# A change to a kernel

A Trainium2 kernel in Tile. Each change is traced through the code before it is run; then its result is given, and at the end why.

## The inputs

From the reference program:

~~~python
D_MODEL = 1024
BATCH = 1
SEQ = 128
DEPTH = 2
DEC_BATCH = 1
DEC_SEQ = 512
PAST_LEN = 128
GRID_W = 64
Q_BLOCK = 128
HEAD_DIM = 64
GA_HEADS = 8
GA_KV_HEADS = 2
NA_HEADS = 8
NA_WIN_ROWS = 8
NA_WIN_COLS = 16
SSM_WIDTH = 512
SSM_GROUP_CH = 16
SSM_GROUPS = SSM_WIDTH // SSM_GROUP_CH
SSM_STATE = 64
D_FF = 2816
N_BRANCH = 3
ROPE_THETA = 10000.0
EPS = 1e-6
STEP_MIN = 1e-3
STEP_MAX = 1e-1
GA_Q_W = GA_HEADS * HEAD_DIM
GA_KV_W = GA_KV_HEADS * HEAD_DIM
NA_W = NA_HEADS * HEAD_DIM
IN_SPLITS = (GA_Q_W, GA_KV_W, GA_KV_W, SSM_WIDTH, NA_W, NA_W, NA_W, N_BRANCH * D_MODEL)
IN_WIDTH = GA_Q_W + 2 * GA_KV_W + SSM_WIDTH + 3 * NA_W + N_BRANCH * D_MODEL
kernel_name = 'hybrid_flow_trunk_step'
~~~

The reference program's inputs, by name, type and shape:

~~~text
x_prompt: float32 [1, 128, 1024]
x_sample: float32 [1, 512, 1024]
c: float32 [1, 1024]
cache_ga_k: float32 [1, 2, 128, 2, 64]
cache_ga_v: float32 [1, 2, 128, 2, 64]
cache_na_k: float32 [1, 2, 128, 8, 64]
cache_na_v: float32 [1, 2, 128, 8, 64]
state_ssm_re: float32 [1, 2, 2, 32, 64]
state_ssm_im: float32 [1, 2, 2, 32, 64]
c_ctx: float32 [1024]
w_mod: float32 [2, 1024, 6144]
b_mod: float32 [2, 6144]
norm_g: float32 [2, 4, 1024]
w_in: float32 [2, 1024, 5888]
qk_norm_g: float32 [2, 2, 64]
na_rpb: float32 [2, 8, 15, 31]
ssm_lam_re: float32 [2, 2, 32, 64]
ssm_lam_im: float32 [2, 2, 32, 64]
ssm_log_step: float32 [2, 2, 32]
ssm_b_re: float32 [2, 2, 32, 64, 16]
ssm_b_im: float32 [2, 2, 32, 64, 16]
ssm_c_re: float32 [2, 2, 32, 16, 64]
ssm_c_im: float32 [2, 2, 32, 16, 64]
ssm_d: float32 [2, 512]
w_glu: float32 [2, 512, 512]
w_br_a: float32 [2, 512, 1024]
w_br_b: float32 [2, 512, 1024]
w_br_c: float32 [2, 512, 1024]
w_out: float32 [2, 1024, 1024]
w_up: float32 [2, 1024, 5632]
conv_w: float32 [2, 3, 5632]
conv_b: float32 [2, 5632]
w_down: float32 [2, 2816, 1024]
~~~

## The kernel

This version passes the check below. Parts that the changes do not touch are left out, as marked.

~~~python
from contextlib import ExitStack
import numpy as np
import concourse.bass as bass
import concourse.tile as tile
from concourse import mybir
from concourse.masks import make_identity
F = mybir.dt.float32
R = mybir.dt.float32r
I32 = mybir.dt.int32
ALU = mybir.AluOpType
AF = mybir.ActivationFunctionType
AX = mybir.AxisListType
NL = 2
D = 1024
NT = 640
HA = 384
EPS = 1e-6
NFF = 22
CP = 643
MAGIC = 12582912.0
INV_2PI = 0.15915494309189535
PI_C1 = 6.28125
PI_C2 = 0.0019350051879882812
PI_C3 = 3.019916050561733e-07
HALF_PI = 1.5707963267948966
PI_MAX = 3.1415925
RSQ_C = float(2.0 ** -64.5 / 2.0886)
HALVES = ((0, HA), (HA, NT - HA))
B_LRE, B_LIM, B_LST, B_H0, B_SD, B_CW, B_CB, B_BM, B_NG, NBLOB = (
    0, 64, 128, 192, 256, 260, 392, 436, 484, 516)
AHEAD = (14, 12)
EARLY = (4, 2)
HALF_U = (0, 4)
HALF_UP = 5
KEEP = {8: 7, NFF: 3}
GROUPS = {8: ((0, 1), (2,), (3, 4)), NFF: ((0, 1, 2), (3, 4))}
ORDER = {8: (range(8), range(1, 8), (1, 2, 7, 6, 5, 4, 3, 0)), NFF: (range(NFF), range(NFF - 1, -1, -1))}
NCH = NL * (134 + sum(k - n for k, n in KEEP.items()))
class Trunk:
    def __init__(self, tc, A, O):
        self.tc, self.nc, self.A, self.O = tc, tc.nc, A, O
        self.held, self.place = {}, {}
        self.keys, self.kept = [], {}
    def top(self):
        return self.tc.high_priority()
    def run_all(self, gen):
        for _ in gen:
            pass
    def weave(self, gen, bg, rate):
        due = 0.0
        for _ in gen:
            due += rate
            while due >= 1.0:
                next(bg, None)
                due -= 1.0
            yield
        yield from bg
    def ps(self):
        self.n_ps += 1
        if self.n_ps % 3 == 0 and not self.apart:
            return self.m1()
        return self.p_mm.tile([128, 512], F, tag="mm", name="mm", bufs=2)
    def m1(self):
        return self.p_m1.tile([128, 512], F, tag="m1", name="m1")
    def tq(self):
        return self.p_tq.tile([128, 512], F, tag="tq", name="tq")
    def px(self):
        return self.p_mx.tile([128, 512], F, tag="mx", name="mx")
    def tp(self, name="tp"):
        return self.p_tp.tile([128, 512], F, tag="tp", name=name)
    def tt(self, out, a, b, op):
        return self.nc.vector.tensor_tensor(out=out, in0=a, in1=b, op=op)
    def mul(self, out, a, b):
        self.tt(out, a, b, ALU.mult)
    def add(self, out, a, b):
        self.tt(out, a, b, ALU.add)
    def sub(self, out, a, b):
        return self.tt(out, a, b, ALU.subtract)
    def ts(self, out, a, s1, op0, s2=None, op1=None):
        if op1 is None:
            self.nc.vector.tensor_scalar(out=out, in0=a, scalar1=s1, scalar2=None, op0=op0)
        else:
            self.nc.vector.tensor_scalar(out=out, in0=a, scalar1=s1, scalar2=s2, op0=op0, op1=op1)
    def stt(self, out, a, s, b, op0, op1):
        self.nc.vector.scalar_tensor_tensor(out=out, in0=a, scalar=s, in1=b, op0=op0, op1=op1)
    def cpy(self, out, a):
        self.nc.vector.tensor_copy(out=out, in_=a)
    def act(self, out, a, func=AF.Copy, scale=None, bias=None, accum=None):
        kw = {}
        if scale is not None:
            kw["scale"] = scale
        if bias is not None:
            kw["bias"] = bias
        if accum is not None:
            kw["accum_out"] = accum
        return self.nc.scalar.activation(out=out, in_=a, func=func, **kw)
    def memset(self, out, value):
        self.nc.vector.memset(out, value)
    def dma(self, out, in_):
        return self.nc.sync.dma_start(out=out, in_=in_)
    def st(self, shape, tag):
        return self.p_st.tile(shape, F, tag=tag, name=tag)
    def split(self, hi, lo, src, scale=None):
        if scale is None:
            return self.act(hi, src), self.sub(lo, src, hi.bitcast(F))
        else:
            self.act(hi, src, scale=scale)
            self.stt(lo, src, scale, hi.bitcast(F), ALU.mult, ALU.subtract)
    def rsqrt(self, ss, n, count, tag):
        ms, y, t = (self.st([128, n], f"rs{x}{tag}") for x in "myt")
        self.ts(ms, ss, 1.0 / count, ALU.mult, EPS, ALU.add)
        self.nc.vector.tensor_scalar(
            out=t.bitcast(I32), in0=ms.bitcast(I32), scalar1=1, scalar2=0x7FFFFFFF,
            op0=ALU.logical_shift_right, op1=ALU.bitwise_xor)
        self.ts(y, t, RSQ_C, ALU.mult)
        for _ in range(3):
            self.stt(t, y, -0.5, y, ALU.mult, ALU.mult)
            self.mul(t, t, ms)
            self.stt(y, t, 1.5, y, ALU.add, ALU.mult)
        return y
    def ws_init(self):
        self.third = None
        self.n_load = self.n_prep = self.n_use = 0
        self.raw_t, self.hl_t = {}, {}
    def ws_load(self, upto):
        while self.n_load < min(upto, NCH):
            if self.n_load in self.hl_t:
                self.n_load += 1
                continue
            pool = self.p_raw
            if self.third is not None and self.n_load % 3 == 2:
                pool = self.third
            t = pool.tile([128, 1024], F, tag="raw", name="raw")
            self.last_ws = self.dma(t, self.A["wst"][self.n_load])
            self.raw_t[self.n_load] = t
            self.n_load += 1
    def ws_prep(self, upto):
        while self.n_prep < min(upto, NCH):
            i = self.n_prep
            self.ws_load(i + 1)
            if i not in self.hl_t:
                if i in self.place:
                    hi, lo = self.place.pop(i)
                else:
                    hi = self.p_hi.tile([128, 1024], R, tag="hi", name="hi")
                    lo = self.p_lo.tile([128, 1024], R, tag="lo", name="lo")
# ... lines 147 to 153 left out
    def ws_early(self, first, n, pool):
        for i in range(first, first + n):
            raw = self.p_raw.tile([128, 1024], F, tag="raw", name="raw")
            self.dma(raw, self.A["wst"][i])
            self.hl_t[i] = [pool.tile([128, 1024], R, tag=f"{x}{i % 2}", name=f"e{x}") for x in ("hi", "lo")]
            self.split(*self.hl_t[i], raw)
    def ws_next(self, *key):
        i = self.n_use
        self.keys.append(key)
        with self.top():
            self.ws_prep(i + 3)
            self.ws_load(i + 5)
        self.n_use += 1
        return self.hl_t.pop(i)
    def w_view(self, K, *key):
        return [t.rearrange("p (k c) -> p k c", k=K) for t in self.ws_next(*key)]
    def w_pair(self, *key):
        t2 = [t.rearrange("p (j k c) -> p j k c", j=2, k=4) for t in self.ws_next(*key)]
        return [[t[:, j] for t in t2] for j in range(2)]
    def mm(self, out, lhsT, rhs, start, stop):
        return self.nc.tensor.matmul(out=out, lhsT=lhsT, rhs=rhs, start=start, stop=stop)
    def transpose(self, out, in_):
        return self.nc.tensor.transpose(out, in_, self.ident)
    def fm_half(self, out, w, a, K, c, n):
        wh, wl = w
        for k in range(K):
            ah, al = (x[:, c:c + n] for x in a(k))
            self.mm(out, wh[:, k, :], ah, k == 0, False)
            self.mm(out, wh[:, k, :], al, False, False)
            self.last_mm = self.mm(out, wl[:, k, :], ah, False, k == K - 1)
    def fm_quarters(self, items):
        banks = (self.ps(), self.ps(), self.ps(), self.tq())
        W = [self.w_view(8, *key) for key, _ in items]
# ... lines 187 to 203 left out
        for i, hf in order:
# ... lines 205 to 251 left out
    def extra(self):
        es = self.es_x = ExitStack()
        self.p_mx = self.pool(es, "mx", 2, space=bass.MemoryType.PSUM)
        self.p_tq = self.pool(es, "tq", space=bass.MemoryType.PSUM)
        self.p_m1 = self.pool(es, "m1", space=bass.MemoryType.PSUM)
        self.apart = False
    def pool(self, es, name, bufs=1, **kw):
        return es.enter_context(self.tc.tile_pool(name=name, bufs=bufs, **kw))
    def scratch(self):
        return self.p_d.tile([128, 1024], F, tag="scratch", name="scratch")
    def slot_m(self, dt=F):
        return self.p_s.tile([128, 8, NT], dt, tag="m", name="m")
    def slot_a(self, shape, dt=F):
        return self.p_s.tile(shape, dt, tag="a", name="a")
    def slot_v(self):
        return self.p_s.tile([128, 6, NT], F, tag="v", name="v")
    def alloc_h(self):
        self.h = [self.p_h.tile([128, 8, NT], R, tag=f"h{i}", name="h") for i in range(2)]
    def setup(self):
        nc, A, c = self.nc, self.A, self.p_c
        dt = lambda shape, name: self.p_d.tile(shape, F, name=name)
# ... lines 273 to 283 left out
        cc = c.tile([128, 16], F, name="cc")
        self.dma(cc, A["cc"])
        self.sgn = c.tile([128, 1], F, name="sgn")
        self.dmask = c.tile([128, 16], F, name="dmask")
        self.ident = c.tile([128, 128], F, name="ident")
# ... lines 289 to 291 left out
        self.scv = c.tile([128, 8, 32], F, name="scv")
# ... lines 293 to 297 left out
        with ExitStack() as es:
# ... lines 299 to 301 left out
            def load(i):
                vec, half = i % 2, i // 2
                t = pool.tile([128, 8, 512], F, tag="wm", name="wm", bufs=3)
                src = A["wmod"][0, vec].rearrange("k p c -> p k c")
                for k in (0, 4):
                    self.first = self.dma(t[:, k:k + 4], src[:, k:k + 4, half * 512:half * 512 + 512])
                wm.append(t)
# ... lines 309 to 326 left out
            def unit(i):
                acc = accs[i] = self.px()
                for k in range(8):
                    for q in range(4):
                        self.mm(acc[32 * q:32 * q + 32, 0:128], self.scv[:, k, :],
                                wm[i][:, k, q * 128:q * 128 + 128], k == 0, k == 7)
            def columns(i):
                self.mod_columns(0, i % 2, accs[i], 128, slice(4 * (i // 2), 4 * (i // 2) + 4), pool)
# ... lines 335 to 385 left out
    def load_blob(self, l):
        t = self.p_c.tile([128, NBLOB], F, tag=f"blob{l}", name=f"blob{l}")
        self.dma(t, self.A["blob"][l])
        self.blob[l] = t
        self.modc[l] = self.p_c.tile([128, 6, 2, 8], F, tag=f"modc{l}", name=f"modc{l}")
    def mod_columns(self, l, vec, acc, n, kb, pool):
        sb = pool.tile([128, 128], F, tag="ad", name="adsb")
        self.act(sb, acc[:, :n])
        self.transpose(acc[:, 256:384], sb)
        self.mod_store(l, vec, acc, n, kb)
    def mod_store(self, l, vec, acc, n, kb):
        nb = n // 128
        src = acc[:, 256:256 + n].rearrange("p (b q r) -> p b q r", b=nb, r=32)[:, :, :, 0:2]
        dst = self.modc[l][:, vec, :, kb].rearrange("p s (q b) -> p b q s", b=nb)
        col = lambda c0: (self.blob[l][:, c0:c0 + 8][:, kb].rearrange("p (q b) -> p b q", b=nb)
                          .unsqueeze(3).to_broadcast([128, nb, 4, 2]))
        self.add(dst, src, col(B_BM + vec * 8))
        if vec in (1, 4):
            self.ts(dst, dst, 1.0, ALU.add)
            self.mul(dst, dst, col(B_NG + 8 * (0 if vec == 1 else 2)))
    def adaln(self, todo, pool, bank, size, bufs):
        groups = [(l, v, list(range(k, min(k + size, 8)))) for l, v in todo for k in range(0, 8, size)]
        chunks = iter([(l, v, k) for l, v in todo for k in range(8)])
        raws = []
        def load():
            i = next(chunks, None)
            if i is not None:
                raws.append(pool.tile([128, 1024], F, tag="ar", name="ar", bufs=bufs))
                self.dma(raws[-1], self.A["wmod"][i])
        for _ in range(bufs - size):
            load()
        for l, v, ks in groups:
            for _ in ks:
                load()
                yield
            ts = [(k, raws.pop(0)) for k in ks]
            acc = bank()
            with self.top(), ExitStack() as es:
                es.enter_context(self.tc.issue_after(self.last_mm.ins))
                for i, (k, t) in enumerate(ts[-1:] + ts[:-1]):
                    for q in range(4):
                        x = self.mm(acc[32 * q:32 * q + 32, 0:256], self.scv[:, k, :], t[:, q * 256:q * 256 + 256],
                                    i == 0, i == len(ks) - 1)
                    if i == 0:
                        es.enter_context(self.tc.issue_after(x.ins))
                if ks[0] == 0:
                    part = pool.tile([128, 256], F, tag="ap", name="ap")
                    self.act(part, acc[:, 0:256])
                else:
                    self.add(part, part, acc[:, 0:256])
            if ks[-1] < 7:
                continue
            if v in (2, 5):
                gb = pool.tile([128, 1024], F, tag="ar", name="gb", bufs=bufs)[:, 0:512].rearrange("p (j c) -> p j c", j=2)
                self.dma(gb, self.A["gb"][l, v // 3])
                self.add(part, part, gb[:, 0])
                self.mul(part, part, gb[:, 1])
                for s in range(2):
                    self.dma(self.ggd[l][v // 3][s].rearrange("o (q c) -> (o q) c", q=4), part[s::32, :])
                continue
            for c in (0, 128):
                self.transpose(acc[:, 256 + c:384 + c], part[:, c:c + 128])
            self.mod_store(l, v, acc, 256, slice(0, 8))
    def norm_in(self, t, xt, xn, rs, l, which):
# ... lines 450 to 452 left out
        h32 = self.p_t.tile([128, 8, 128], F, tag="h32", name="h32", bufs=2)
# ... lines 454 to 468 left out
    def tails(self, outs, xt, nxt):
        n, cp = len(outs), {}
        ss = self.st([128, 3, 2], "ss1")
        with self.top():
            for i, (t, o) in enumerate(outs.items()):
                cp[t] = self.p_t.tile([128, D], F, tag="cp", name="cp", bufs=3)
                for hf in range(2):
                    c = slice(hf * 512, hf * 512 + 512)
                    junk = self.p_t.tile([128, 512], F, tag="jk", name="jk")
# ... lines 478 to 496 left out
    def tok_down(self, name, l, K, src, tiles, outs, order, last):
        parts, order = {}, list(order)
        def tiles_of(k):
            return (0, 1, 2) if K == 8 and k == 0 and tiles == (0, 1) else tiles
        def prep(i):
            if i < len(order):
                k = order[i]
                ts = tiles_of(k)
                c0, n = ts[0] * 128, len(ts) * 128
                hi = self.p_sp.tile([128, HA], R, tag="sph", name="sph")
                lo = self.p_sp.tile([128, HA], R, tag="spl", name="spl")
                s, sc = src(k, c0, n)
                self.split(hi[:, :n], lo[:, :n], s, sc)
                parts[k] = hi, lo
        def flags(t):
            self.n_mm[t] = self.n_mm.get(t, 0) + 1
            return self.n_mm[t] == 1, self.n_mm[t] == K
# ... lines 514 to 551 left out
    def out_phase(self, name, K, src, l, which, nxt):
        if which == 0:
            room = [self.slot_a([128, 5, 1024], R), self.p_s.tile([128, 3, 1024], R, tag="v", name="keep")]
# ... lines 555 to 566 left out
        with ExitStack() as es:
            self.p_t = self.pool(es, "tail", side="right")
            self.gg = [self.p_t.tile([128, D], F, tag=f"gg{s}", name="gg") for s in range(2)]
# ... lines 570 to 573 left out
            for tiles, order in zip(GROUPS[K], ORDER[K]):
# ... lines 575 to 582 left out
                xt = {t: self.p_t.tile([128, D], F, tag="x", name="xt", bufs=3) for t in tiles}
# ... lines 584 to 598 left out
    def mixer(self, l):
        with ExitStack() as ey:
            p_y = self.pool(ey, "y")
            with ExitStack() as ek, ExitStack() as ec:
                p_z = self.pool(ek, "z")
                zt = p_z.tile([128, 5, NT], F, tag="zt", name="zt")
                va = p_z.tile([128, 6, 128], F, tag="va", name="va")
                HS = self.slot_a([128, 82, 2, 32])
                U = self.slot_v().rearrange("p a (b c) -> p a b c", c=80) if l else self.U0
# ... lines 608 to 616 left out
                p_k = self.pool(ek, "kst")
                p_q = self.pool(ek, "ga")
                with ExitStack() as eb:
                    p_b = self.pool(eb, "s5b", side="right")
                    with self.top():
                        self.s5_scan(l, p_z, HS)
                    self.dma(self.O["ssm"][l], HS[:, 16].rearrange("p r g -> p (r g)"))
                    zq, zkv = self.zqkv(l, zt, va)
                    self.run_all(zq)
                    self.run_all(zkv)
                    self.gqa_prep(l, p_k, p_y, zt)
                    self.apart = True
                    self.es_x.close()
                    p_sc = self.pool(ec, "sc", 2, space=bass.MemoryType.PSUM)
                    gqa = self.gqa(p_q, p_sc, zt, va)
                    if l == 0:
                        p_mod = self.pool(ec, "mod")
                        gqa = self.weave(gqa, self.adaln([(0, v) for v in (2, 3, 4, 5)], p_mod, self.tp, 3, 3), 1.6)
                    self.run_all(gqa)
                    self.M = self.slot_m()
                    gates = self.gates(l, p_q)
                    for _ in range(AHEAD[l]):
                        next(gates)
                    for _ in self.s5_out(l, p_b, HS):
                        next(gates, None)
                with ExitStack() as eg:
                    G = self.glu(l, self.pool(eg, "gelu", side="right"))
# ... lines 644 to 647 left out
            with ExitStack() as en:
                p_na = self.pool(en, "na")
                self.VN = self.p_s.tile([128, 6, 512], F, tag="v", name="vn")
# ... lines 651 to 653 left out
    def dense_gqa(self, l, G):
        yield from self.br(l, 1, lambda k: (G[:, 0, k], G[:, 1, k]))
        self.Ga = self.slot_a([128, 8, NT])
        for j in range(8):
            self.dma(self.Ga[:, j], self.gd[0][j])
    def gates(self, l, pool):
        items = []
        for b, js in ((1, range(8)), (0, range(8)), (2, range(EARLY[l]))):
            for j in js:
                def evac(half, ps, c, n, b=b, j=j):
                    if b == 1:
                        self.act(self.M[:, j, c:c + n], ps, AF.Tanh, scale=0.5)
                        return
                    t = pool.tile([128, n], F, tag=f"gst{half}", name="gst")
                    self.act(t, ps, AF.Tanh, scale=0.5)
                    self.dma(self.gd[b][j][:, c:c + n], t)
                items.append((("gate", l, b, j), evac))
        return self.fm_run(items)
    def mix_out(self, l):
        M = self.M
        self.out_phase("w_out", 8, lambda k, c, n: (M[:, k, c:c + n], 0.5), l, 0, (l, 1))
    def zu(self, l, U):
        items = self.zu_items(l, U)
        if l == 0:
            yield from self.zu0
            items = items[2:]
        yield from self.fm_run(items, HALF_U[l])
    def zu_items(self, l, U):
        items = []
        for j in range(4):
            def evac(half, ps, c, n, j=j):
                u = U[:, j]
                self.act(u[:, :, c // 8:(c + n) // 8].rearrange("p t c -> p c t"),
                         ps.rearrange("p (c t) -> p c t", t=8))
                if half == 1:
                    self.dma(self.ud[j].rearrange("t p c -> p t c"), u)
            items.append((("zu", l, j), evac))
        return items
    def zqkv(self, l, zt, va):
        def copy(t, dst, src):
            if t % 2:
                self.cpy(dst, src)
            else:
                self.act(dst, src)
        def ev_q(t, o):
            copy(t, zt[:, t, 0:512], o)
        def ev_kv(t, o):
            self.act(zt[:, t, 512:640], o[:, 0:128])
            copy(t, va[:, t], o[:, 128:256])
            if t == 0:
                self.dma(self.O["ga_v"][l], va[:, 0])
        self.dma(va[:, 5], self.A["cva"][l])
        return self.tm_run("zq", l, 2, 512, ev_q), self.tm_run("zkv", l, 4, 256, ev_kv)
    def nv(self, l, VN):
        def evac(t, o):
            self.act(VN[:, t], o)
            if t == 0:
                self.dma(self.O["na_v"][l], VN[:, 0])
        self.dma(VN[:, 5], self.A["cvn"][l])
        return self.tm_run("nv", l, 2, 512, evac)
    def gate(self, l, b, dst, js=range(8)):
        items = []
        for j in js:
            def evac(half, ps, c, n, j=j):
                self.act(dst[:, j, c:c + n], ps, AF.Tanh, scale=0.5)
            items.append((("gate", l, b, j), evac))
        return self.fm_run(items)
    def br(self, l, b, y, G=None):
        M = self.M
        for jj in range(4):
            w2 = self.w_pair("br", l, b, jj)
            for j in range(2 * jj, 2 * jj + 2):
                for c, n in HALVES:
# ... lines 727 to 729 left out
                    with self.top():
                        if G is None:
                            self.stt(m, m, 1.0, ps[:, :n], ALU.add, ALU.mult)
                        else:
                            g = G[:, j, c:c + n]
                            self.stt(g, g, 1.0, ps[:, :n], ALU.add, ALU.mult)
                            self.add(m, m, g)
                yield
    def scores(self, out, q, k, klo, qv, kv):
        self.mm(out, qv(q), kv(k), True, False)
        self.mm(out, qv(q), kv(klo), False, True)
    def transpose_P(self, parts, pool, npt):
        pt = []
        for g in range(0, len(parts), 4):
            n = len(parts[g:g + 4])
            tp = self.tp("PT")
            for i, x in enumerate(parts[g:g + 4]):
                self.transpose(tp[:, i * 128:i * 128 + 128], x)
            sb = pool.tile([128, 512], F, tag="PT", name="PT", bufs=npt)
            self.act(sb[:, :n * 128], tp[:, :n * 128])
            pt.extend(sb[:, i * 128:i * 128 + 128] for i in range(n))
        return pt
    def softmax(self, P, src, nk):
        m, sm, r = (self.st([128, 2], x) for x in ("mx", "sm", "rc"))
        for hh in range(2):
            c = slice(hh, hh + 1)
            wide = len(src[hh].shape) == 3
            self.nc.vector.tensor_reduce(out=m[:, c], in_=src[hh], axis=AX.XY if wide else AX.X, op=ALU.max, negate=True)
            o = P[:, hh, :nk]
            self.act(o.rearrange("p (b c) -> p b c", b=2) if wide else o, src[hh], AF.Exp, bias=m[:, c],
                     accum=sm[:, c])
            self.nc.vector.reciprocal(out=r[:, c], in_=sm[:, c])
            self.ts(P[:, hh, :nk], P[:, hh, :nk], r[:, c], ALU.mult)
    def pv(self, o, units, v):
        with ExitStack() as es:
            first = True
            for u in range(len(units) - 1, -1, -1):
                tiles, pt = units[u]
                n = len(tiles)
                for i in range(n - 1, -1, -1):
                    for hh in range(2):
                        x = self.mm(o[hh * 64:hh * 64 + 64, u * 128:u * 128 + 128], v(tiles[i], hh), pt[2 * i + hh],
                                    i == n - 1, i == 0)
                    if first:
                        es.enter_context(self.tc.issue_after(x.ins))
                        first = False
        self.last_mm = x
    def gqa(self, pool, p_sc, zt, va):
        for p in range(4):
            q = self.stack(pool, zt, p)
            for t in (1, 2, 3, 4, 0):
                self.gqa_unit(pool, p_sc, p, t, q, va)
                yield
    def gqa_prep(self, l, pool, p_y, zt):
        nc, A = self.nc, self.A
        tab = p_y.tile([128, 5, 512], F, tag="y1", name="ropes")
        jk = tab[:, 3:5].rearrange("p a b -> p (a b)")[:, 0:NT]
        rope = tab[:, 0].rearrange("p (s t d) -> p s t d", s=2, t=4)
        GC, GS = (tab[:, i].rearrange("p (t q d) -> p t q d", t=4, q=2) for i in (1, 2))
        self.dma(tab[:, 0], A["rope"].rearrange("p s t d -> p (s t d)"))
        g = tab[:, 4, 256:384].rearrange("p (a d) -> p a d", a=2)
        ck2 = tab[:, 4, 0:256].rearrange("p (a k) -> p a k", a=2)
        self.dma(g.rearrange("p a d -> p (a d)"), A["qkg"][l].to_broadcast([128, 128]))
        kst = self.kst = pool.tile([128, 4, 768], R, tag="kst", name="kst")
        gsw = g.rearrange("p q (a f n) -> p q a f n", a=2, f=2)[:, :, :, ::-1, :]
        for q in range(2):
            self.mul(GC[:, :, q, :], rope[:, 0], g[:, q:q + 1, :].to_broadcast([128, 4, 64]))
            for t in range(4):
                self.mul(GS[:, t, q, :].rearrange("p (a f n) -> p a f n", a=2, f=2),
                         rope[:, 1, t].rearrange("p (a f n) -> p a f n", a=2, f=2), gsw[:, q])
        ss = self.st([128, 5, 10], "ssq")
        for t in range(5):
            self.act(jk, zt[:, t], AF.Square)
            nc.vector.tensor_reduce(out=ss[:, t, :], in_=jk.rearrange("p (h d) -> p h d", d=64), axis=AX.X, op=ALU.add)
        rs = self.rsqrt(ss.rearrange("p t h -> p (t h)"), 50, 64, "q").rearrange("p (t h) -> p t h", t=5)
        for t in range(5):
            z3 = zt[:, t].rearrange("p (h d) -> p h d", d=64)
            self.mul(z3, z3, rs[:, t, :].unsqueeze(2).to_broadcast([128, 10, 64]))
            for q, h0, nh in ((0, 0, 8), (1, 8, 2)):
                zz = z3[:, h0:h0 + nh]
                if t == 0:
                    self.mul(zz, zz, g[:, q:q + 1, :].to_broadcast([128, nh, 64]))
                else:
                    j3 = jk.rearrange("p (h d) -> p h d", d=64)[:, :nh]
                    v5 = lambda x: x.rearrange("p h (a f n) -> p h a f n", a=2, f=2)
                    gs = GS[:, t - 1, q, :].rearrange("p (a f n) -> p a f n", a=2, f=2)
                    self.mul(v5(j3), v5(zz)[:, :, :, ::-1, :], gs.unsqueeze(1).to_broadcast([128, nh, 2, 2, 16]))
                    self.mul(zz, zz, GC[:, t - 1, q:q + 1, :].to_broadcast([128, nh, 64]))
                    self.add(zz, zz, j3)
            if t == 0:
                self.dma(self.O["ga_k"][l], zt[:, 0, 512:640])
        b = self.transposed(zt, 512, self.tq)
        for kv in range(2):
            for o in (0, 64):
                self.dma(ck2[o:o + 64, kv], A["ckt"][l][kv * 64:kv * 64 + 64])
        for b, c, n in b:
            for kv in range(2):
                r = slice(kv * 64, kv * 64 + 64)
                for o in (0, 64):
                    hi, lo = (kst[o:o + 64, i + kv, c:c + n] for i in (0, 2))
                    self.act(hi, b[r, :n])
                    self.sub(lo, b[r, :n], hi.bitcast(F))
        hi, lo = (kst[:, i:i + 2, 640:768] for i in (0, 2))
        self.act(hi, ck2)
        self.sub(lo, ck2, hi.bitcast(F))
        self.ya = p_y.tile([128, 4, NT], F, tag="y1", name="ya")
    def transposed(self, zt, c0, bank):
        b = []
        for ts in ((0, 1, 2, 3), (4,)):
            b.append(bank())
            for t in ts:
                self.transpose(b[-1][:, (t % 4) * 128:(t % 4 + 1) * 128], zt[:, t, c0:c0 + 128])
        return (b[0], 0, 512), (b[1], 512, 128)
    def stack(self, pool, zt, p):
        q = pool.tile([128, 2, NT], R, tag="qst", name="qst")
        r0 = 64 * (p // 2)
        for b, c, n in self.transposed(zt, p * 128, self.tp):
            for hh in range(2):
                r = slice(hh * 64, hh * 64 + 64)
                hi, lo = slice(r0, r0 + 64), slice(64 - r0, 128 - r0)
                self.act(q[hi, hh, c:c + n], b[r, :n], scale=0.125)
                self.stt(q[lo, hh, c:c + n], b[r, :n], 0.125, q[hi, hh, c:c + n].bitcast(F), ALU.mult, ALU.subtract)
        return q
    def gqa_unit(self, pool, p_sc, p, t, q, va):
        kv = p // 2
        k, klo = self.kst[:, kv], self.kst[:, 2 + kv]
        nk = 640 if t else 128
        qv = lambda x: x[:, t * 128:t * 128 + 128]
        sc = []
        for hh in range(2):
            sc.append(p_sc.tile([128, 1024], F, tag="sc", name="sc"))
            for a, c0, n in ((0, 128, 320), (512, 448, 320)) if t else ((0, 0, 128),):
                self.scores(sc[hh][:, a:a + n], q[:, hh], k, klo, qv, lambda x: x[:, c0:c0 + n])
        P = pool.tile([128, 2, 640], F, tag="P", name="P", bufs=2)
        self.softmax(P, [x.rearrange("p (b c) -> p b c", b=2)[:, :, :320] if t else x[:, :128] for x in sc], nk)
        pt = self.transpose_P([P[:, hh, kt * 128:kt * 128 + 128] for kt in range(nk // 128) for hh in range(2)], pool, 3)
        o = self.tp("y")
        self.pv(o, [([1, 2, 3, 4, 5] if t else [0], pt)], lambda vt, hh: va[:, vt, kv * 64:kv * 64 + 64])
        c = t * 128
        self.act(self.ya[:, p, c:c + 128], o[:, 0:128])
    def neighbourhood(self, l, p_na, p_y, Ga):
        ops = self.na_operands(0, p_na)
        self.nmask = p_na.tile([128, 2, 256], F, tag="nmask", name="nmask")
        self.dma(self.nmask, self.A["nmask"])
        yield from self.na_proj(l, 0, ops)
        ya = self.na_parts(1, p_na)
        for p in range(4):
            self.split(*ya(p), self.ya[:, p])
        yc = p_y.tile([128, 4, NT], F, tag="y1", name="yc")
        self.na_pair(p_na, yc, 0, ops)
        yield from self.br(l, 0, ya, Ga)
        Gc = self.slot_a([128, 8, NT])
        late = list(range(EARLY[l], 8))
        for j in range(EARLY[l]):
            self.dma(Gc[:, j], self.gd[2][j])
        for p, js in ((1, ()), (2, late[:2]), (3, late[2:])):
            ops = self.na_operands(p, p_na)
            yield from self.na_proj(l, p, ops)
            self.na_pair(p_na, yc, p, ops)
            yield from self.gate(l, 2, Gc, js)
        ycr = self.na_parts(0, p_na)
        for p in range(4):
            self.split(*ycr(p), yc[:, p])
        yield from self.br(l, 2, ycr, Gc)
    def na_pair(self, pool, yc, p, ops):
        q, kk, bias, _, _ = ops
        due = []
        for b in (4, 0, 1, 2, 3):
            nk = 128 if b == 4 else 384
            qc = 0 if b == 4 else 192 + 128 * b
            qv = lambda x: x[:, qc:qc + 128]
            def kv(x):
                if b == 3:
                    return x[:, 128:896].rearrange("p (u v) -> p u v", v=128)[:, 0::2, :]
                c0 = (128, 256, 512, 0, 0)[b]
                return x[:, c0:c0 + nk]
            P = pool.tile([128, 2, 384], F, tag="P", name="Pn", bufs=2)
            for hh in range(2):
                sc = self.tq() if (5 * hh + b) % 3 == 0 else self.px()
                self.scores(sc[:, 0:nk], q[hh], kk[:, hh], kk[:, 2 + hh], qv, kv)
                cc = 0 if b == 4 else 128 if b % 2 else 256
                if b < 4:
                    bb = bias[:, hh, 1 if b == 3 else 0, :].rearrange("p (r g c) -> p g r c", r=8, g=4)
                    for c0, g0, ng in ((0, 0, 2), (256, 2, 2)) if b % 2 else ((0, 0, 4),):
                        v = lambda x: x[:, c0:c0 + 64 * ng].rearrange("p (g r c) -> p g r c", g=ng, r=8)
                        self.add(v(P[:, hh]), v(sc), bb[:, g0:g0 + ng])
                self.act(P[:, hh, cc:cc + 128], sc[:, cc:cc + 128])
            self.softmax(P, [P[:, hh, :nk] for hh in range(2)], nk)
            n = nk // 128
            pt = self.transpose_P([P[:, hh, i * 128:i * 128 + 128] for i in range(n) for hh in range(2)], pool, 5)
            tiles = ([1, 2, 5], [2, 5, 3], [3, 4, 5], [1, 5, 4], [0])[b]
            due.append((b, tiles, pt))
            if len(due) < 2 and b != 3:
                continue
            o = self.tp("y")
            self.pv(o, [x[1:] for x in due], lambda vt, hh: self.VN[:, vt, (2 * p + hh) * 64:(2 * p + hh) * 64 + 64])
            y = yc[:, p]
            for i, (b2, _, _) in enumerate(due):
                c = slice(i * 128, i * 128 + 128)
                if b2 == 3:
                    self.act(y[:, 576:640], o[:, i * 128:i * 128 + 64])
                    self.act(y[:, 128:192], o[:, i * 128 + 64:i * 128 + 128])
                else:
                    q0 = 0 if b2 == 4 else 192 + 128 * b2
                    self.act(y[:, q0:q0 + 128], o[:, c])
            due = []
    def na_bias(self, l):
        rp = self.A["rpbp"]
        td = self.scratch().rearrange("p c -> (p c)")[0:122880].rearrange("(q h k) -> q h k", h=8, k=480)
        for q0, n, o in ((0, 8, 8), (8, 8, -16), (16, 16, 0)):
            src = bass.AP(tensor=rp.tensor, offset=rp[l].offset + 23 + o, ap=[[64, 120], [-1, n], [1, 32]])
            self.dma(td[q0:q0 + n].rearrange("q h (d k) -> (h d) q k", k=32), src)
        for kind in range(2):
            for part in range(2):
                q0 = 16 + part * 8 if kind == 0 else 8 - part * 8
                t8 = td[q0:q0 + 8, :, 224:480]
                src = bass.AP(tensor=t8.tensor, offset=t8.offset, ap=[[480, 64], [-32, 8], [1, 256]])
                self.dma(self.bx[kind][part * 64:part * 64 + 64].rearrange("(r q) h k -> (q h) r k", r=8), src)
    def na_tiles(self, i, pool, dt=R):
        return (pool.tile([128, 4992], R, tag=f"set{i}", name="set"),
                pool.tile([128, 1408], dt, tag=f"sf{i}", name="sf"))
    def na_operands(self, p, pool):
        t, f = self.na_tiles(p % 2, pool, F)
        kk = t[:, 0:3584].rearrange("p (i c) -> p i c", i=4)
        q = [t[:, 3584 + i * 704:4288 + i * 704] for i in range(2)]
        ck2 = f[:, 1024:1280].rearrange("p (h k) -> p h k", h=2)
        return q, kk, f[:, 0:1024].rearrange("p (h i k) -> p h i k", h=2, i=2), ck2, f[:, 1280:1408]
    def na_parts(self, i, pool):
        t, f = (x[:, :n].rearrange("p (i k c) -> p i k c", i=2, c=NT)
                for x, n in zip(self.na_tiles(i, pool), (3840, 1280)))
        return lambda k: [t[:, i, k] if k < 3 else f[:, i, 0] for i in range(2)]
    def na_proj(self, l, p, ops):
        q, kk, bias, ck2, kc = ops
        for hh in range(2):
            for o in (0, 64):
                self.dma(ck2[o:o + 64, hh], self.A["cknt"][l, p][hh * 64:hh * 64 + 64])
        for kind in range(2):
            self.dma(bias[:, :, kind, :], self.bx[kind][:, 2 * p:2 * p + 2, :])
        def evac_q(half, ps, c, n):
            for hh in range(2):
                r, o = slice(hh * 64, hh * 64 + 64), slice(64 - hh * 64, 128 - hh * 64)
                for s, w, d in ((0, n, c), (128, 64, NT))[:2 - half]:
                    src, hi = ps[r, s:s + w], q[hh][r, d:d + w]
                    self.act(hi, src, scale=0.125)
                    self.stt(q[hh][o, d:d + w], src, 0.125, hi.bitcast(F), ALU.mult, ALU.subtract)
        def evac_k(half, ps, c, n):
            c += 128 * half
            for hh in range(2):
# ... lines 978 to 992 left out
    def s5_params(self, l, pool):
        nc, blob = self.nc, self.blob[l]
        lre, lim, lst = (blob[:, o:o + 64] for o in (B_LRE, B_LIM, B_LST))
        tmp = pool.tile([128, 11, 64], F, tag="tmp", name="s5t")
# ... lines 997 to 1001 left out
        PW = pool.tile([128, 2, 9, 64], F, tag="PW", name="PW")
# ... lines 1003 to 1017 left out
        W = pool.tile([128, 4, 64], F, tag="W", name="W")
# ... lines 1019 to 1041 left out
        A8 = self.p_c.tile([128, 3, 32], F, tag=f"A8{l}", name="A8")
# ... lines 1043 to 1047 left out
    def s5_bbar(self, sp, blk, pool):
        W = self.w4.rearrange("p i (d g) -> p i d g", d=2)
        wv = lambda i: W[:, i, :, blk * 8:blk * 8 + 8].unsqueeze(3).to_broadcast([128, 2, 8, 16])
        x = pool.tile([128, 2, 8, 16], F, tag="bx", name="bx")
        out = []
        for n, (a, b, op) in enumerate(((0, 3, ALU.add), (2, 1, ALU.subtract))):
            o = pool.tile([128, 2, 8, 16], F, tag=f"bS{n}", name="bS")
            self.mul(o, wv(a), sp[:, n])
            self.mul(x, wv(b), sp[:, 1 - n])
            self.tt(o, o, x, op)
            out.append(o)
        return out
    def pw_view(self, ri, d, g0, n, ks):
        v = self.pw[:, ri, ks, d * 32 + g0:d * 32 + g0 + n].rearrange("p k g -> p g k")
        return v.unsqueeze(3).to_broadcast(list(v.shape) + [16])
    def s5_bases(self, l):
# ... lines 1064 to 1067 left out
        for blk in range(4):
            sps.append(pool.tile([128, 2, 2, 8, 16], F, tag="s5p", name="s5p", bufs=2))
# ... lines 1070 to 1073 left out
        for blk in range(4):
            sp = sps[blk]
            bS, bSp = self.s5_bbar(sp, blk, pool)
            bz = pool.tile([128, 2, 4, 2, 32], F, tag=f"bz{blk}", name="bz")
# ... lines 1078 to 1082 left out
            for d in range(2):
                for hf in range(2):
# ... lines 1085 to 1089 left out
                    BT = pool.tile([128, 512], F, tag="BT", name="BT", bufs=2)
# ... lines 1091 to 1093 left out
    def s5_product(self, pool, blk, d, hf, n, ks, r, im, room=None):
        gs = slice(hf * 4, hf * 4 + 4)
        t2 = pool.tile([128, 4, 9, 16], F, tag="pr2", name="pr2")[:, :, 0:n]
        o = (room or pool).tile([128, 4, 9, 16], F, tag="pr", name="pr", bufs=2)[:, :, 0:n]
        bc = lambda x: x[:, d, gs].unsqueeze(2).to_broadcast([128, 4, n, 16])
        self.mul(o, self.pw_view(0, d, blk * 8 + hf * 4, 4, ks), bc(r))
        self.mul(t2, self.pw_view(1, d, blk * 8 + hf * 4, 4, ks), bc(im))
        self.add(o, o, t2)
        return o
    def s5_taps(self, l, bank, room):
        pool = self.p_s5
        for blk in range(4):
            sp = pool.tile([128, 2, 2, 8, 16], F, tag="s5p", name="s5p", bufs=2)
            self.dma(sp.rearrange("p a d g h -> p (a d g h)"), self.A["s5p"][l, blk][:, 512:1024])
            cS = pool.tile([128, 2, 2, 8, 16], F, tag="cS", name="cS")
# ... lines 1109 to 1111 left out
            for d in range(2):
                for hf in range(2):
                    ks = slice(0, 9) if d == 0 else slice(8, None, -1)
                    CL = self.s5_product(pool, blk, d, hf, 9, ks, cS[:, 0], cS[:, 1], d and room).rearrange("p g k h -> p g (k h)")
# ... lines 1116 to 1128 left out
            Kc = pool.tile([128, 15, 16], F, tag="Kc", name="Kc")
# ... lines 1130 to 1138 left out
    def s5_pre(self, l, es, bank):
        self.p_s5 = self.pool(es, "s5pre", side="right")
        room = self.pool(es, "taps", side="right")
        yield from self.s5_bases(l)
        yield from self.s5_taps(l, bank, room)
    def u_load(self, U, blk, g0=0, n=8):
        src = self.ud[blk].rearrange("t (h g) c -> (t h) g c", g=8)
        self.dma(U, src[:, g0:g0 + n])
        return U
    def s5_sums(self, l, us, HS):
        self.memset(HS[:, 0], 0.0)
        self.cpy(HS[:, 17].rearrange("p r g -> p (r g)"), self.blob[l][:, B_H0:B_H0 + 64])
        bts = self.p_s.tile([128, 10, 4, 128], F, tag="m", name="bts")
        for i in range(0, 16, 2):
            blk, d = i // 4, i // 2 % 2
            if i % 4 == 0:
                U = self.u_load(us[:, 4 + blk % 2], blk)
            E = []
# ... lines 1157 to 1182 left out
    def s5_scan(self, l, pool, HS):
        a8 = self.a8[l]
        for s in range(64):
            n = 2 if s < 16 else 1
            cur, nxt = (HS[:, s + o::17][:, :2] if n == 2 else HS[:, s + 17 + o:s + 18 + o] for o in (0, 1))
            x, y = (pool.tile([128, 2, 2, 32], F, tag="sx", name="sx", bufs=2)[:, :n] for _ in range(2))
            self.mul(x, cur, a8[:, 0].unsqueeze(1).unsqueeze(1).to_broadcast([128, n, 2, 32]))
            self.mul(y, cur[:, :, ::-1], a8[:, 1:3].unsqueeze(1).to_broadcast([128, n, 2, 32]))
            self.add(nxt, nxt, x)
            self.add(nxt, nxt, y)
    def s5_states(self, blk, hf, pool, HS):
        HK = pool.tile([128, 2, 2, 2, 80], F, tag="HK", name="HK", bufs=2)
        for d in range(2):
            g0 = d * 16 + blk * 4 + hf * 2
            for par in range(2):
                for ri in range(2):
                    hv = HS[par * 64:par * 64 + 64, :, ri, g0:g0 + 2].rearrange("p s g -> p g s")
                    dst = HK[ri * 64:ri * 64 + 64, d, :, par]
                    dl = dst[:, :, 16:80].rearrange("p a (g r) -> p a g r", g=8)
                    lat = hv[:, :, 17:81].rearrange("p a (r g) -> p a g r", r=8)
                    if d == 0:
                        self.act(dst[:, :, 0:16], hv[:, :, 0:16])
                        self.act(dl, lat)
                    else:
                        self.act(dst[:, :, 0:16], hv[:, :, 15::-1])
                        self.act(dl, lat[:, :, ::-1, ::-1])
        return HK
    def s5_out(self, l, pool, HS):
        ring = self.slot_v().rearrange("p a b -> p (a b)")
        for blk in range(4):
            md = self.md[blk].rearrange("t h g c -> (t h) g c")
            dst = self.yd[blk].rearrange("t (h g) c -> (t h) g c", g=8)
            for hf in range(2):
                CL = [ring[:, 1152 * hf + 576 * d:1152 * hf + 576 * d + 576] for d in range(2)]
                for d in range(2):
                    self.dma(CL[d], self.cd[blk][d][:, hf])
                CL = [x.rearrange("p (g c) -> p g c", g=4) for x in CL]
                Mt = ring[:, 2304 + 512 * hf:2816 + 512 * hf].rearrange("p (g c) -> p g c", g=4)
                self.dma(Mt, md[:, hf * 4:hf * 4 + 4])
                U = self.u_load(pool.tile([128, 4, 80], F, tag="U", name="U", bufs=2), blk, hf * 4, 4)
                HK = self.s5_states(blk, hf, pool, HS)
                ps = self.ps()
                for g in range(4):
# ... lines 1226 to 1229 left out
                ys = pool.tile([128, 320], F, tag="ys", name="ys", bufs=2)
                q = pool.tile([128, 320], F, tag="ys", name="q", bufs=2)
                self.act(ys, ps[:, 0:320])
                self.act(q, ys, AF.Square)
                self.ts(q, q, 0.044715, ALU.mult, 1.0, ALU.add)
                self.mul(q, q, ys)
                self.act(q, q, AF.Tanh, scale=0.7978845608028654)
                self.stt(ys, q, 1.0, ys, ALU.add, ALU.mult)
                self.dma(dst[:, hf * 4:hf * 4 + 4], ys.rearrange("p (g c) -> p g c", g=4))
                yield
    def natural(self, y, c=0, n=NT):
        return y.rearrange("p (t c) -> p c t", t=8)[:, c // 8:(c + n) // 8]
    def glu(self, l, pool):
        yp = self.slot_v()[:, 0:4]
        G = self.slot_a([128, 2, 4, NT], R)
        ct = lambda x: x.rearrange("p (c t) -> p c t", t=8)
        for j in range(4):
            self.dma(yp[:, j].rearrange("p (t c) -> p t c", t=8), self.yd[j].rearrange("t p c -> p t c"))
# ... lines 1248 to 1251 left out
        for c, n in HALVES:
            for j in range(4):
                ps = self.ps()
                with self.top():
                    self.fm_half(ps[:, :n], w[j], lambda k: (G[:, 0, k], G[:, 1, k]), 4, c, n)
                    th = pool.tile([128, HA], F, tag="th", name="ths", bufs=2)[:, :n]
# ... lines 1258 to 1264 left out
    def ffn(self, l):
# ... lines 1266 to 1271 left out
        with ExitStack() as es:
# ... lines 1273 to 1277 left out
            for i in range(3):
                us.append(p_u.tile([128, CP], F, tag=f"u{i}", name="u"))
# ... lines 1280 to 1301 left out
    def up_phase(self, l, f, us, pool, blob, ahead):
        items = []
        for i in range(2 * NFF):
            j, g = divmod(i, 2)
            ci = j + NFF * g
            def evac(half, ps, c, n, i=i, ci=ci, g=g, j=j):
# ... lines 1308 to 1313 left out
                cv = pool.tile([128, CP], F, tag=f"c{g}{j % 2}", name="c")
# ... lines 1315 to 1329 left out
PERM = np.arange(512).reshape(8, 8, 8).transpose(1, 0, 2).reshape(-1)
SWAP = np.arange(512).reshape(4, 8, 16).transpose(0, 2, 1).reshape(-1)
OUTS = {"y": (5, 128, 1024), "ga_k": (2, 128, 128), "ga_v": (2, 128, 128), "na_kt": (2, 4, 128, 128),
        "na_v": (2, 128, 512), "ssm": (2, 128, 64)}
INS = {"x": (5, 128, 1024), "cc": (128, 16), "wmod": (NL, 6, 8, 128, 1024), "gb": (NL, 2, 128, 2, 256),
# ... lines 1335 to 1337 left out
def rope_tables():
    t = np.arange(512)
    pos = np.stack([t // 64, t % 64]).astype(np.float32)
    inv = (np.float32(10000.0) ** (-np.arange(16, dtype=np.float32) / np.float32(16))).astype(np.float32)
    ang = pos[:, :, None] * inv
    cos, sin = np.cos(ang).astype(np.float32), np.sin(ang).astype(np.float32)
    c, s = np.zeros((2, 512, 2, 2, 16), np.float32)
    for a in range(2):
        for f in range(2):
            c[:, a, f], s[:, a, f] = cos[a], sin[a] * (2 * f - 1)
    return np.stack([v.reshape(512, 64)[PERM].reshape(4, 128, 64) for v in (c, s)]).transpose(2, 0, 1, 3)
def na_mask():
    m = np.full((128, 2, 8, 32), -1e30, np.float32)
    for p in range(128):
        part, c = divmod(p, 64)
        first = part * 8 + c % 8
        m[p, 0, :, first:first + 16] = 0
        m[p, 1, :, 16 - 16 * part:32 - 16 * part] = 0
    return m.reshape(128, 2, 256)
def fm(w):
    return w.reshape(-1, 128, w.shape[1]).transpose(1, 0, 2).reshape(128, -1)
# ... lines 1359 to 1381 left out
def lay_out(inputs, keys):
    f = lambda k: np.asarray(inputs[k])
    A = {}
# ... lines 1385 to 1424 left out
    A["dmask"] = np.tile(np.eye(16, dtype=np.float32), (8, 1))
    return {k: np.ascontiguousarray(v) for k, v in A.items()}
def kernel(**inputs):
# ... lines 1428 to 1430 left out
    A = {k: nc.dram_tensor(f"in_{k}", v, F, kind="ExternalInput").ap() for k, v in INS.items()}
    O = {k: nc.dram_tensor(f"out_{k}", v, F, kind="ExternalOutput").ap() for k, v in OUTS.items()}
# ... lines 1433 to 1447 left out
~~~

## The check

Each version is built for the chip and then run in the instruction-level simulator with its race detector on. The run must end, and the outputs must be finite and agree with the reference within bounds. A version can fail by a data race, a semaphore race, a deadlock, NaN or inf, wrong values, a read of memory that it has not written, or a refusal by the build. The simulator fills memory that was never written with NaN and refuses most reads of bytes that still belong to an earlier tile. Tile gives a tile its slot at its first write; tiles of one tag take their slots in the order in which the code first writes them, while other ready work may be reordered; a deadlock over slots is found when the kernel is built. The race detector takes semaphore waits and drains, with what follows from them, as order. Queue order serves between TensorE's matmuls and transposes, except in the row-tile case below; on another engine it does not order a compute instruction's write after an earlier compute instruction's read, whatever the distance. It also counts as data races, when nothing orders them, two engines on one PSUM bank and 32-partition quadrant, reads included; two matmuls from different row tiles of one tiling mode into one bank and quadrant; and two Pool instructions in which different Q7 cores both read or both write the same 16 partitions, the cores being counted from each operand's start partition. A wait on an engine's compute instruction covers its earlier compute instructions. Most reads of SBUF or PSUM bytes last written under another tensor's name are refused, padding included.

## Change 1, to the kernel above

~~~diff
--- before.py
+++ after.py
@@ -32,6 +32,7 @@
 EARLY = (4, 2)
 HALF_U = (0, 4)
 HALF_UP = 5
+RUNS = (((1, 2), (3, 4), (0,)), ((1, 2), (3, 4, 0)))
 KEEP = {8: 7, NFF: 3}
 GROUPS = {8: ((0, 1), (2,), (3, 4)), NFF: ((0, 1, 2), (3, 4))}
 ORDER = {8: (range(8), range(1, 8), (1, 2, 7, 6, 5, 4, 3, 0)), NFF: (range(NFF), range(NFF - 1, -1, -1))}
@@ -628,7 +629,7 @@
                     self.apart = True
                     self.es_x.close()
                     p_sc = self.pool(ec, "sc", 2, space=bass.MemoryType.PSUM)
-                    gqa = self.gqa(p_q, p_sc, zt, va)
+                    gqa = self.gqa(l, p_q, p_sc, zt, va)
                     if l == 0:
                         p_mod = self.pool(ec, "mod")
                         gqa = self.weave(gqa, self.adaln([(0, v) for v in (2, 3, 4, 5)], p_mod, self.tp, 3, 3), 1.6)
@@ -664,7 +665,7 @@
                     if b == 1:
                         self.act(self.M[:, j, c:c + n], ps, AF.Tanh, scale=0.5)
                         return
-                    t = pool.tile([128, n], F, tag=f"gst{half}", name="gst")
+                    t = self.pt_tile(pool, 2 * half or 4, 4, 1 + len(RUNS[l][-1]))[:, :n]
                     self.act(t, ps, AF.Tanh, scale=0.5)
                     self.dma(self.gd[b][j][:, c:c + n], t)
                 items.append((("gate", l, b, j), evac))
@@ -738,17 +739,21 @@
     def scores(self, out, q, k, klo, qv, kv):
         self.mm(out, qv(q), kv(k), True, False)
         self.mm(out, qv(q), kv(klo), False, True)
-    def transpose_P(self, parts, pool, npt):
+    def transpose_P(self, parts, pool, npt, nh):
         pt = []
         for g in range(0, len(parts), 4):
             n = len(parts[g:g + 4])
             tp = self.tp("PT")
             for i, x in enumerate(parts[g:g + 4]):
                 self.transpose(tp[:, i * 128:i * 128 + 128], x)
-            sb = pool.tile([128, 512], F, tag="PT", name="PT", bufs=npt)
+            sb = self.pt_tile(pool, n, npt, nh)
             self.act(sb[:, :n * 128], tp[:, :n * 128])
             pt.extend(sb[:, i * 128:i * 128 + 128] for i in range(n))
         return pt
+    def pt_tile(self, pool, n, npt, nh):
+        if n == 2:
+            return pool.tile([128, 256], F, tag="PTh", name="PTh", bufs=nh)
+        return pool.tile([128, 512], F, tag="PT", name="PT", bufs=npt)
     def softmax(self, P, src, nk):
         m, sm, r = (self.st([128, 2], x) for x in ("mx", "sm", "rc"))
         for hh in range(2):
@@ -774,11 +779,25 @@
                         es.enter_context(self.tc.issue_after(x.ins))
                         first = False
         self.last_mm = x
-    def gqa(self, pool, p_sc, zt, va):
+    def gqa(self, l, pool, p_sc, zt, va):
         for p in range(4):
             q = self.stack(pool, zt, p)
-            for t in (1, 2, 3, 4, 0):
-                self.gqa_unit(pool, p_sc, p, t, q, va)
+            for ts in RUNS[l]:
+                units = []
+                for t in ts:
+                    units.append(self.gqa_unit(pool, p_sc, p, t, q, 1 + len(RUNS[l][-1])))
+                    if t != ts[-1]:
+                        yield
+                o = self.tp("y")
+                c = p // 2 * 64
+                self.pv(o, units, lambda vt, hh: va[:, vt, c:c + 64])
+                y, n = self.ya[:, p], 128 * len(ts)
+                if ts[-1]:
+                    self.act(y[:, ts[0] * 128:ts[0] * 128 + n], o[:, 0:n])
+                else:
+                    if n > 128:
+                        self.act(y[:, ts[0] * 128:NT], o[:, 0:n - 128])
+                    self.act(y[:, 0:128], o[:, n - 128:n])
                 yield
     def gqa_prep(self, l, pool, p_y, zt):
         nc, A = self.nc, self.A
@@ -850,7 +869,7 @@
                 self.act(q[hi, hh, c:c + n], b[r, :n], scale=0.125)
                 self.stt(q[lo, hh, c:c + n], b[r, :n], 0.125, q[hi, hh, c:c + n].bitcast(F), ALU.mult, ALU.subtract)
         return q
-    def gqa_unit(self, pool, p_sc, p, t, q, va):
+    def gqa_unit(self, pool, p_sc, p, t, q, nh):
         kv = p // 2
         k, klo = self.kst[:, kv], self.kst[:, 2 + kv]
         nk = 640 if t else 128
@@ -862,11 +881,8 @@
                 self.scores(sc[hh][:, a:a + n], q[:, hh], k, klo, qv, lambda x: x[:, c0:c0 + n])
         P = pool.tile([128, 2, 640], F, tag="P", name="P", bufs=2)
         self.softmax(P, [x.rearrange("p (b c) -> p b c", b=2)[:, :, :320] if t else x[:, :128] for x in sc], nk)
-        pt = self.transpose_P([P[:, hh, kt * 128:kt * 128 + 128] for kt in range(nk // 128) for hh in range(2)], pool, 3)
-        o = self.tp("y")
-        self.pv(o, [([1, 2, 3, 4, 5] if t else [0], pt)], lambda vt, hh: va[:, vt, kv * 64:kv * 64 + 64])
-        c = t * 128
-        self.act(self.ya[:, p, c:c + 128], o[:, 0:128])
+        parts = [P[:, hh, kt * 128:kt * 128 + 128] for kt in range(nk // 128) for hh in range(2)]
+        return [1, 2, 3, 4, 5] if t else [0], self.transpose_P(parts, pool, 4, nh)
     def neighbourhood(self, l, p_na, p_y, Ga):
         ops = self.na_operands(0, p_na)
         self.nmask = p_na.tile([128, 2, 256], F, tag="nmask", name="nmask")
@@ -916,10 +932,10 @@
                 self.act(P[:, hh, cc:cc + 128], sc[:, cc:cc + 128])
             self.softmax(P, [P[:, hh, :nk] for hh in range(2)], nk)
             n = nk // 128
-            pt = self.transpose_P([P[:, hh, i * 128:i * 128 + 128] for i in range(n) for hh in range(2)], pool, 5)
+            pt = self.transpose_P([P[:, hh, i * 128:i * 128 + 128] for i in range(n) for hh in range(2)], pool, 4, 2)
             tiles = ([1, 2, 5], [2, 5, 3], [3, 4, 5], [1, 5, 4], [0])[b]
             due.append((b, tiles, pt))
-            if len(due) < 2 and b != 3:
+            if b not in (1, 3):
                 continue
             o = self.tp("y")
             self.pv(o, [x[1:] for x in due], lambda vt, hh: self.VN[:, vt, (2 * p + hh) * 64:(2 * p + hh) * 64 + 64])
@@ -1219,7 +1235,9 @@
                 CL = [x.rearrange("p (g c) -> p g c", g=4) for x in CL]
                 Mt = ring[:, 2304 + 512 * hf:2816 + 512 * hf].rearrange("p (g c) -> p g c", g=4)
                 self.dma(Mt, md[:, hf * 4:hf * 4 + 4])
-                U = self.u_load(pool.tile([128, 4, 80], F, tag="U", name="U", bufs=2), blk, hf * 4, 4)
+                U = pool.tile([128, 4, 80], F, tag="U", name="U") if hf else (
+                    ring[:, 3328:3648].rearrange("p (g c) -> p g c", g=4))
+                self.u_load(U, blk, hf * 4, 4)
                 HK = self.s5_states(blk, hf, pool, HS)
                 ps = self.ps()
                 for g in range(4):
~~~

### Trace

1. The hunks in order.
   - `RUNS`: new constant. Layer 0 has runs (1,2), (3,4), (0,). Layer 1 has (1,2), (3,4,0).
   - `mixer`: passes `l` to `gqa`.
   - `gates`: the staging tile of tag `gst{half}` becomes a `pt_tile` of pool `p_q`.
   - `transpose_P` and `pt_tile`: groups of two blocks go to a new tag `PTh`, [128,256], with `nh` slots; the others stay in `PT` with `npt` slots.
   - `gqa`: one `pv` and one `tp` bank for a whole run of units, then evacuation into `self.ya`.
   - `gqa_unit`: returns the tile list and transposed blocks; `PT` gets 4 slots instead of 3.
   - `na_pair`: `PT` 5 slots to 4, `PTh` 2 slots; `pv` runs only at b = 1 and b = 3.
   - `s5_out`: `U` for hf = 0 moves into `ring[:, 3328:3648]`; for hf = 1 it uses one pool slot.

2. Gate staging. `pt_tile(pool, 2 * half or 4, 4, ...)[:, :n]`: half 0 gives `0 or 4` = 4, so a `PT` tile of 512 columns cut to 384. Half 1 gives 2, so a `PTh` tile of 256 columns cut to 256. `HALVES` is ((0,384),(384,256)), so both widths fit. `nh` is `1 + len(RUNS[l][-1])`: 2 for layer 0, 4 for layer 1, the same expression as `gqa` passes, so the tag's slot count is consistent in `p_q`. Each tile is written by `act` and read by a DMA, which frees it with no other dependency. This closes.

3. Slots in `gqa`. A unit with t > 0 has nk = 640, five blocks, ten parts: groups of 4, 4, 2, hence two `PT` and one `PTh`. Unit 0 has nk = 128, two parts: one `PTh`.
   - Run (1,2): four `PT` of 4 and two `PTh`, of 2 (layer 0) or 4 (layer 1).
   - Run (3,4): the same in layer 0.
   - Run (0,): one `PTh`.
   - Run (3,4,0) in layer 1: four `PT` of 4 and three `PTh` of 4.
   All tiles of any run can be live together, so the shared `pv` can begin. The P tag, 2 slots, is released by the transposes of each unit and does not wait for `pv`.

4. Output of a `gqa` run. `pv` writes `o[hh*64:..., u*128:...]`, at most 3 × 128 = 384 columns of a 512-column bank. For (3,4,0): n = 384, `ts[-1]` is 0, so `y[:, 384:640]` takes `o[:, 0:256]` and `y[:, 0:128]` takes `o[:, 256:384]`. For (0,): n = 128, only the second copy, from `o[:, 0:128]`. For (1,2): `y[:, 128:384]` from `o[:, 0:256]`. Every column of `ya` is written once. `va` is sliced with `c = p // 2 * 64`, which equals the old `kv * 64`; `c` is not rebound before `pv` runs. Values hold.

5. Does one unit's start flag spoil another unit's sum in the shared bank? The Trainium skill's PSUM page says a `first_mm` clears the bits of the whole 2 KiB bank on the quadrants it writes. `pv` emits unit u's whole group before unit u−1's, and the two hh halves lie in different quadrants. A finished group loses only bits, not data. A hazard would need the scheduler to interleave two units after the first matmul. The copies to `PT` and `PTh` are now separate tags, so the last `PTh` could in principle be ready before an older `PT`; no printed line settles how the builder places such matmuls. It stays a possibility only.

6. `s5_out`. `ring` has 6 × 640 = 3840 columns. CL ends at 1152 + 1152 = 2304; `Mt` for hf = 1 ends at 2816 + 512 = 3328. `U` at 3328:3648 overlaps nothing and is 320 columns, 4 × 80. It is loaded by the DMA before its use and the tile is tracked, so the next blk's load waits for the earlier readers. Its consumer lines are left out. The hf = 1 pool tile with one slot waits for the previous blk's readers; nothing holds those back.

7. Space. In `p_q` layer 1: `PT` +2048 bytes, `PTh` +4096, `gst` −2560, so +3584 per partition; layer 0 +1536; `p_b` −1280. The total cannot be formed because pool contents are left out. In `p_na`: 4 × 2048 + 2 × 1024 = 10240, equal to the old 5 × 2048, so no growth.

8. Slots in `na_pair`, with `transpose_P(..., pool, 4, 2)`. The loop runs b = 4, 0, 1, 2, 3.
   - b = 4: nk = 128, n = 1, two parts, one group of 2: `PTh` tile #1. `b not in (1, 3)` is true, so continue.
   - b = 0: nk = 384, n = 3, six parts, groups of 4 and 2: `PT` #1 and `PTh` #2. Continue.
   - b = 1: again six parts: `PT` #2 and `PTh` #3. Now `pv` runs with three units in `due`.
   `PT` needs 2 of 4. `PTh` needs three live tiles, and its count is 2. Before the change the first `pv` held (4, 0), three tiles of five, so the old grouping never approached this limit.

9. Can `PTh` #1 be released before #3 is written? Its only readers are the `pv` matmuls of unit u = 0 (b = 4), with `pt[0]` and `pt[1]`. `pv` counts down: `for u in range(len(units) - 1, -1, -1)`, so the first is u = 2, i = n − 1 = 2, hh = 0, reading `pt[2 * i + hh]` = `pt[4]`. Parts 4 and 5 are the second group of b = 1, which is `PTh` #3. After that matmul `es.enter_context(self.tc.issue_after(x.ins))` adds an edge from every later matmul of the block to x. So:
   - x reads `PTh` #3, and needs the `act` copy into it;
   - that copy needs a slot, hence the release of `PTh` #1 (or #2);
   - #1 is released after u = 0's matmuls, #2 after u = 1's;
   - both come after x by the `issue_after` edge.
   This is a cycle. Tiles of one tag get their slots in code order, so #3 cannot take a slot ahead of #1 or #2 to escape it.

10. Could a different tile satisfy #3? `pool` is `p_na`, and `PTh` appears there only through `transpose_P` with `bufs=nh` = 2, so no third slot exists. The second group, b = 2 and 3, has two `PTh` and would fit. The fault lies in the first call, p = 0 of layer 0, and does not depend on timing.

11. Weighing. The gqa runs, the gate staging and the `U` move check out in the printed lines; the bank interleave and the space total are only possible faults. The `PTh` cycle in `na_pair` holds for every schedule, and slot deadlocks surface while the kernel is built. The forecast is a deadlock over the `PTh` slots.

Verdict before the run: it deadlocks (chance of passing: 3 in 100).

### Result

The version deadlocked.

~~~text
DeadlockException: Deadlock detected!
Tile PTh_6066 (needed by I-6067, InstActivation from kernel.py::97) is waiting for a slot of tag 'PTh' (without tag= or offset=, a tile's tag is its name) of pool 'na' (bufs=2); all of that tag's slots are held by PTh_5996, PTh_6030.
Tile sf_7268 (needed by I-7269, InstDMACopy from kernel.py::101) is waiting for a slot of tag 'sf1' of pool 'na' (bufs=1); all of that tag's slots are held by sf_6442.
Tile Pn_6597 (needed by I-6601, InstActivation from kernel.py::97) is waiting for a slot of tag 'P' of pool 'na' (bufs=2); all of that tag's slots are held by Pn_6086, Pn_6120.
Tile tq_6623 (needed by I-6624, InstMatmult from kernel.py::175) is waiting for a slot of tag 'tq' (without tag= or offset=, a tile's tag is its name) of pool 'tq' (bufs=1); all of that tag's slots are held by tq_6602.
Tile mx_6657 (needed by I-6658, InstMatmult from kernel.py::175) is waiting for a slot of tag 'mx' (without tag= or offset=, a tile's tag is its name) of pool 'mx' (bufs=2); all of that tag's slots are held by mx_6598, mx_6628.
Tile set_7267 (needed by I-7306, InstActivation from kernel.py::97) is waiting for a slot of tag 'set1' of pool 'na' (bufs=1); all of that tag's slots are held by set_6441.
Tile hi_7622 (needed by I-7624, InstActivation from kernel.py::97) is waiting for a slot of tag 'hi' (without tag= or offset=, a tile's tag is its name) of pool 'hi' (bufs=3); all of that tag's slots are held by hi_7209, hi_7275, hi_7343.
Tile raw_7626 (needed by I-7627, InstDMACopy from kernel.py::101) is waiting for a slot of tag 'raw' (without tag= or offset=, a tile's tag is its name) of pool 'raw' (bufs=2); all of that tag's slots are held by raw_7279, raw_7347.
Tile mm_7384 (needed by I-7385, InstMatmult from kernel.py::175) is waiting for a slot of tag 'mm' (without tag= or offset=, a tile's tag is its name) of pool 'mm' (bufs=2); all of that tag's slots are held by mm_7281, mm_7314.
[cut]
~~~

## Trying a fix

Steps 8 and 9 found this fault. PTh_6066 is the third tile, b = 1; PTh_5996 and PTh_6030 are those of b = 4 and b = 0, filling pool 'na' (bufs=2). The cut message's other waits likely follow. The repair needs at least three `PTh` slots.

~~~diff
--- before.py
+++ after.py
@@ -933,5 +933,5 @@
             self.softmax(P, [P[:, hh, :nk] for hh in range(2)], nk)
             n = nk // 128
-            pt = self.transpose_P([P[:, hh, i * 128:i * 128 + 128] for i in range(n) for hh in range(2)], pool, 4, 2)
+            pt = self.transpose_P([P[:, hh, i * 128:i * 128 + 128] for i in range(n) for hh in range(2)], pool, 3, 4)
             tiles = ([1, 2, 5], [2, 5, 3], [3, 4, 5], [1, 5, 4], [0])[b]
             due.append((b, tiles, pt))
~~~

The first group needs three `PTh` and two `PT`, the second two of each, so each shared `pv` can start and later tiles wait only for an earlier `pv`. Three `PT` and four `PTh` slots take 3 × 2048 + 4 × 1024 = 10240 bytes, as before the change. What remains is a fault hidden behind the deadlock, such as the order of matmuls in a shared bank. Chance of passing: 86 in 100.

The patched version passed the check.

The pass confirms that the `PTh` cycle is gone and that both pools fit; the matmul order in a shared bank is shown only for the order that was built, and the patched version was not run on a chip. The patch cures the fault and keeps the group of three. It gives up one `PT` slot: the fourth `PT`, at b = 3, needs a slot that the first `pv` frees. No run tested the cut from 4 to 3 alone.

## Why change 1 failed

The rule is a count: when a consumer's first instruction reads the newest tile of a tag and `issue_after` puts the readers of the group's other tiles behind it, the tag needs a slot for every one of its tiles in the group. It comes from the order of `pv` and the tool's slot report. Before the change all groups shared one tag with `bufs=5`: three tiles for (4, 0), four for (1, 2), two for b = 3.

On a chip. The build stops while the instructions are being ordered, so no program exists and nothing reaches a chip.

The trace in hindsight. Steps 8 and 9 decided it, by the count of `PTh` tiles and by the `issue_after` edge. One remark in step 8 is wrong, though nothing rests on it: "the old grouping never approached this limit". The old group (1, 2) held four tiles of five; only (4, 0) held three. Step 6 leaned on left-out consumer lines, and step 5 left the shared-bank interleave open as a guess. The patched version carries the same `gqa` runs, gate staging and ring `U`, and passed in the simulator. Its two tags in pool `na` take 10240 bytes per partition, as before the change, and it was built, so the space doubt of step 7 is closed for it. Whether the doubt of step 5 could arise on another schedule was not tested.

To carry over. When a change lets one consumer gather more units, or splits a tag by tile size, count the live tiles per tag up to the consumer's first instruction. If that instruction reads the newest tile of a tag and the readers of the tag's other tiles are ordered after it, `bufs` must cover all of them.
